# A change to a kernel

A Trainium2 kernel in raw Bass. Each change is traced through the code before it is run; then its result is given, and at the end why.

## The inputs

From the reference program:

~~~python
D_MODEL = 1024
BATCH = 1
SEQ = 256
DEPTH = 2
DEC_BATCH = 8
DEC_SEQ = 8
PAST_LEN = 1024
PAGE_SIZE = 128
HEAD_DIM = 64
N_MIX_HEADS = D_MODEL // HEAD_DIM
A_HEADS = 6
B_HEADS = 5
C_HEADS = N_MIX_HEADS - A_HEADS - B_HEADS
C_DK = 64
C_DV = HEAD_DIM
D_MIX = (A_HEADS + B_HEADS) * HEAD_DIM + C_HEADS * C_DV
D_FF = 2816
MOBA_BLOCK = 256
MOBA_TOPK = 3
MOBA_Q_BLOCK = 16
FOX_Q_BLOCK = 128
HGRN_CHUNK = 64
ROPE_THETA = 10000.0
FOX_BIAS_INIT = 2.0
EPS = 1e-6
NEG_BIG = -1e30
IN_SPLIT_SIZES = (A_HEADS * HEAD_DIM,) * 3 + (B_HEADS * HEAD_DIM,) * 3 + (B_HEADS,) + (C_HEADS * C_DK, C_HEADS * C_DK, C_HEADS * C_DV, C_HEADS * C_DV)
D_IN = sum(IN_SPLIT_SIZES)
kernel_name = 'hymba_moba_fox_hgrn2_macaron_step'
~~~

The reference program's inputs, by name, type and shape:

~~~text
x_prompt: float32 [1, 256, 1024]
x_sample: float32 [8, 8, 1024]
cache_moba_k: float32 [2, 80, 128, 6, 64]
cache_moba_v: float32 [2, 80, 128, 6, 64]
cache_fox_k: float32 [2, 80, 128, 5, 64]
cache_fox_v: float32 [2, 80, 128, 5, 64]
cache_fox_logf: float32 [2, 80, 128, 5]
state_hgrn: float32 [2, 8, 5, 64, 64]
page_table: int32 [8, 8]
norm_ffn1_g: float32 [2, 1024]
ffn1_w_gate: float32 [2, 1024, 2816]
ffn1_w_up: float32 [2, 1024, 2816]
ffn1_w_down: float32 [2, 2816, 1024]
norm_mix_g: float32 [2, 1024]
w_in: float32 [2, 1024, 3397]
fox_f_bias: float32 [2, 5]
hgrn_lb_logits: float32 [2, 320]
hgrn_norm_g: float32 [2, 64]
w_out: float32 [2, 1024, 1024]
norm_ffn2_g: float32 [2, 1024]
ffn2_w_gate: float32 [2, 1024, 2816]
ffn2_w_up: float32 [2, 1024, 2816]
ffn2_w_down: float32 [2, 2816, 1024]
norm_final_g: float32 [1024]
~~~

## The kernel

This version passes the check below. Parts that the changes do not touch are left out, as marked.

~~~python
import itertools
from contextlib import ExitStack
import numpy as np
import concourse.bass as bass
from concourse import mybir
F32 = mybir.dt.float32
F32R = mybir.dt.float32r
I32 = mybir.dt.int32
U32 = mybir.dt.uint32
ALU = mybir.AluOpType
ACT = mybir.ActivationFunctionType
AX = mybir.AxisListType
ds = bass.ds
D, SEQ, DEPTH, DB, DS = 1024, 256, 2, 8, 8
PAST, PAGE = 1024, 128
HD, AH, BH, CH = 64, 6, 5, 5
FF = 2816
NS = DB * DS
NT = SEQ + NS
KT_D = D // 128
FT = FF // 128
NPG = PAST // PAGE
NPOOL = DB * NPG * 5 // 4
BLK = 256
NBLK = PAST // BLK
EPS, NEG = 1e-6, -1e30
SCALE = HD ** -0.5
AW, BW = AH * HD, BH * HD
NH = AH + BH
ROWS = 112
# ... lines 31 to 54 left out
KEY_OUTS, VALUE_OUTS = (0, 2), (1, 3)
# ... lines 56 to 61 left out
GU, DOWN, WIN, WOUT = FT // 2, 6, WIN_CHUNKS // 2, 4
OFF = {"ffn1": 0, "down1": GU, "win": GU + DOWN, "wout": GU + DOWN + WIN,
       "ffn2": GU + DOWN + WIN + WOUT, "down2": 2 * GU + DOWN + WIN + WOUT}
USES = 2 * GU + 2 * DOWN + WIN + WOUT
# ... lines 66 to 89 left out
    half = HD // 2
# ... lines 91 to 127 left out
BLOCKS = DB * NBLK
def ring_units():
    order = []
    for L in range(DEPTH):
# ... lines 132 to 152 left out
END0 = LEVEL0 + 9
RING = 3
# ... lines 155 to 159 left out
    reads, previous, done, last = {}, {}, {}, {}
    for name in ring_units():
        bank, act = ring_bank(*name), read_by_act(name)
# ... lines 163 to 165 left out
        last[bank] = name
# ... lines 167 to 170 left out
        self.eng, self.sem, self.base, self.n = eng, sem, 0, 0
# ... lines 172 to 176 left out
    def link(self, ins):
        self.mark(ins)
        self.catch_up()
# ... lines 180 to 185 left out
def trunk(nc, a, outs):
    ctx = ExitStack()
    with ctx:
        def sb(name, shape, dt=F32, into=ctx):
            return into.enter_context(nc.sbuf_tensor(name, shape, dt))
        def sem(name):
            return ctx.enter_context(nc.semaphore(name))
        X = sb("X", [128, KT_D * NT + 64])
        xt = lambda k: X[:, k * NT:(k + 1) * NT]
        K = sb("K", [128, NC_COLS])
        cst = lambda name: K[:, C[name][0]:C[name][0] + C[name][1]]
# ... lines 197 to 200 left out
        pages = sb("pages", [1, DB * NPG], I32)
# ... lines 202 to 206 left out
        sqsum = sb("sqsum", [128, NT])
        rstd = sb("rstd", [128, NT])
        tmp = [sb(f"tmp{j}", [128, NT]) for j in range(4)]
        with ExitStack() as r8:
            key_pages = sb("key_pages", [128, 4, 768], F32, r8)
            weight_rows = sb("weight_rows", [ROWS, PAST], F32, r8)
        raw = [sb(f"raw{s}", [128, 8, 256]) for s in range(2)]
        with ExitStack() as r9:
            keys_t = [sb(f"keys_t{n}", [128, 12, 128], F32, r9) for n in range(2)]
            weight_cols = sb("weight_cols", [128, 9, ROWS], F32, r9)
        whi, wlo = [sb("whi0", [128, 8, 256], F32R)], [sb("wlo0", [128, 8, 256], F32R)]
        with ExitStack() as r0:
            whi.append(sb("whi1", [128, 8, 256], F32R, r0))
            wlo.append(sb("wlo1", [128, 8, 256], F32R, r0))
        idle = sb("idle", [128, 2 * 8 * 256])
        with ExitStack() as r1:
# ... lines 223 to 234 stand in the diff
        toks = sb("toks", [128, 5 * 384])
        tok = lambda tt: tokp[:, tt, :] if tt < 2 else toks[:, :]
        tokf = sb("tokf", [128, 3, BH])
        with ExitStack() as r6:
            oh = sb("oh", [128, 8, NT], F32R, r6)
            ol = sb("ol", [128, 8, NT], F32R, r6)
# ... lines 241 to 246 stand in the diff
        minus_max = sb("minus_max", [ROWS, DB, NBLK + 1])
        masked_max = sb("masked_max", [ROWS, NBLK + 1])
# ... lines 249 to 252 left out
        page_column = b[0][0:DB * NPG, 0:1 + DEPTH].bitcast(I32)
# ... lines 254 to 268 left out
        past_of = past[:, :].rearrange("p (l h b g) -> p l b g h", l=DEPTH, h=BH, b=DB)
# ... lines 270 to 273 left out
        PS = ctx.enter_context(nc.psum_tensor("PS", [128, 8, 512], F32))
# ... lines 275 to 278 left out
        wout_in = sem("wout_in")
# ... lines 280 to 300 left out
        rows_turned, rows_copied_dve, rows_copied_act = sem("rows_turned"), sem("rows_copied_dve"), sem("rows_copied_act")
        prompt_scores_ready, prompt_probs_ready, prompt_probs_turned, prompt_probs_copied, prompt_out_ready, prompt_out_copied, prompt_max_ready, prompt_exp_ready, prompt_scores_read = (
            sem(n) for n in ("prompt_scores_ready", "prompt_probs_ready", "prompt_probs_turned", "prompt_probs_copied", "prompt_out_ready", "prompt_out_copied",
                             "prompt_max_ready", "prompt_exp_ready", "prompt_scores_read"))
# ... lines 305 to 311 left out
        k_in = [sem(f"k_in{j}") for j in range(4)]
        v_in = [sem(f"v_in{j}") for j in range(NPG)]
        read_act = [sem(f"read_act{j}") for j in range(RING)]
# ... lines 315 to 319 left out
        keys_turned, block_scores_done, block_max_ready, row_max_ready, weights_ready = (
            sem(n) for n in ("keys_turned", "block_scores_done", "block_max_ready", "row_max_ready", "weights_ready"))
        products_cleared, forget_copied = sem("products_cleared"), sem("forget_copied")
        past_in, new_max_ready, new_weights_ready, factors_ready, weights_scaled = (
            sem(n) for n in ("past_in", "new_max_ready", "new_weights_ready", "factors_ready", "weights_scaled"))
# ... lines 325 to 327 left out
            sem(n) for n in ("x_turned", "gains_turned", "gains_ready", "past_logf_turned", "past_sums_ready", "later_pages_ready"))
        past_sums_copied = sem("past_sums_copied")
# ... lines 330 to 336 stand in the diff
        wu = [a["ffn1_w_up"], a["ffn2_w_up"]]
        wd = [a["ffn1_w_down"], a["ffn2_w_down"]]
        gu_v = lambda w: w.rearrange("l (k p) n -> p (l k) n", p=128)
        def tile_done(eng, j, first_ready, n, s, use):
            if j == 0:
                eng.wait_ge(first_ready, n + 1)
            else:
                eng.wait_ge(w_free[s], use + 2)
# ... lines 345 to 347 left out
        def _(sp):
            def fill(s, use, parts):
                sp.wait_ge(split_done[s], use + 1)
                for n, (dst, src) in enumerate(parts):
                    ins = sp.dma_start(dst, src)
                    ins.then_inc(raw_in[s], 16 if len(parts) == 2 else 32)
# ... lines 354 to 357 left out
            def down_chunks(f, L):
                wdv = wd[f].rearrange("l (k p) n -> p (l k) n", p=128)
                with sp.Fori(0, 2) as m:
                    for n in range(6):
                        dp, kk = divmod(n, 3)
                        nk = 8 if kk < 2 else FT - 16
                        fill(n % 2, L * USES + OFF[f"down{f + 1}"] + m * 3 + n // 2,
                             [(raw[n % 2][:, 0:nk, :], wdv[:, ds(L * FT + kk * 8, nk), ds(m * 512 + dp * 256, 256)])])
# ... lines 366 to 376 stand in the diff
                sp.dma_start(x_rows[n], xp[n]).then_inc(x_in[n], 16)
            sp.dma_start(x_rows[2][0:NS, :], a["x_sample"].rearrange("b t d -> (b t) d")).then_inc(x_in[2], 16)
            gu_chunk(0, 0, 0)
            sp.dma_start(pages[:, :], a["page_table"].rearrange("(o b) n -> o (b n)", o=1)).then_inc(page_table_in, 16)
            sp.dma_start(K[:, 128:], a["consts"][:, 128:]).then_inc(tables_in, 16)
            sp.wait_ge(page_table_in, 16)
            for L in range(DEPTH):
# ... lines 384 to 387 left out
                for c in range(WIN_CHUNKS):
                    s = c % 2
                    parts, second = [], None
                    for j in range(min(2, WIN_TILES - 2 * c)):
                        cols, _ = TILES[2 * c + j]
                        w = 128 // len(cols)
                        parts.append((raw[s][:, :, 128 * j:128 * j + w], winv[:, ds(L * 8, 8), cols[0]:cols[0] + w]))
                        if len(cols) == 2:
                            second = raw[s][:, :, 128 * j + 64:128 * j + 128], winv[:, ds(L * 8, 8), cols[1]:cols[1] + 64]
                    fill(s, L * USES + OFF["win"] + c // 2, parts)
                    if second is not None:
# ... lines 399 to 447 stand in the diff
                    nh = 2 - p0 // 64
                    sp.dma_start(outs["hgrn_state_prompt"][ds(L, 1), 0, hs:hs + nh, :, :].rearrange("l h d e -> (l h d) e"),
                                 prompt_state[p0:128, j, :]).then_inc(out_st, 16)
                    sp.dma_start(outs["hgrn_state_sample"][ds(L, 1), :, hs:hs + nh, :, :].rearrange("l b h d e -> (l h d) b e"),
                                 states[p0:128, j, :, :]).then_inc(out_st, 16)
                sp.wait_ge(keys_turned, (L + 1) * BLOCKS * 3)
# ... lines 454 to 459 left out
                for s, w in ((0, wg[0]), (1, wu[0])):
                    fill(s, L * USES + USES, [(raw[s][:, :, :], gu_v(w)[:, ds(nl * 8, 8), 0:256])])
            for n in range(3):
                sp.wait_ge(y_copied_act, n + 1)
                sp.wait_ge(y_copied_dve, n + 1)
                rows = 128 if n < 2 else NS
                r0 = 0 if n < 2 else 128 - NS
                dst = outs["y_prompt"].rearrange("b (n p) d -> (b n) p d", p=128)[n] if n < 2 else \
# ... lines 468 to 474 stand in the diff
        @block.gpsimd
        def _(pool):
# ... lines 477 to 484 left out
            vmv = a["cache_moba_v"].rearrange("l n p h d -> p (l n) (h d)")
            vfv = a["cache_fox_v"].rearrange("l n p h d -> p (l n) (h d)")
            pool.wait_ge(past_sums_copied, 1)
# ... lines 488 to 519 stand in the diff
            def hi(s, use, nk=8, w=256, halves=0):
                act.wait_ge(raw_in[s], (use + 1) * 32)
                if halves:
                    act.wait_ge(second_half_in[s], halves * 16)
                act.wait_ge(w_free[s], use + 1)
                act.activation(whi[s][:, 0:nk, 0:w], raw[s][:, 0:nk, 0:w], ACT.Copy).then_inc(hi_done[s], 1)
            def norm(w):
# ... lines 527 to 530 left out
                act.activation(rstd[:, :], PS[:, 7, 0:NT], ACT.Sqrt, bias=cst("eps"), scale=1.0 / D).then_inc(rms_ready, 1)
# ... lines 532 to 590 left out
            for L in range(DEPTH):
# ... lines 592 to 601 left out
                for c in range(2, WIN_CHUNKS):
# ... lines 603 to 628 left out
                    if c == 13:
                        copy_rows(7)
                        act.wait_ge(lower_bounds_ready, 1)
                        for j in range(3):
                            act.activation(b[0][:, j * NT:(j + 1) * NT], b[3][:, j * NT:(j + 1) * NT], ACT.Ln,
                                           bias=lbt[:, L, j:j + 1], scale=lbt[:, L, 3 + j:4 + j]).then_inc(rec_logf_ready, 1)
# ... lines 635 to 643 left out
                def block_exp(i):
                    q, n = divmod(i, NBLK)
                    Q = L * DB + q
                    act.wait_ge(block_max_ready, Q * NBLK + n + 1)
                    if Q:
                        act.wait_ge(weights_scaled, 5 * (Q - 1) + n + 1)
                        settle(act)
                    act.activation(weight_rows[:, 256 * n:256 * n + 256], PS[0:ROWS, 3 + n % 2, 256 * (n // 2):256 * (n // 2) + 256], ACT.Exp,
                                   bias=minus_max[:, q, n:n + 1], accum_out=exp_sums[:, q, n:n + 1]).then_inc(weights_ready, 1)
                def new_exp(q):
                    if q == 0:
                        act.wait_ge(new_max_ready, L + 1)
                    act.activation(new_row_all[:, q, :], new_row_all[:, q, :], ACT.Exp, bias=minus_max[:, q, NBLK:NBLK + 1],
                                   accum_out=exp_sums[:, q, NBLK:NBLK + 1]).then_inc(new_weights_ready, 1)
                def block_factors(q):
                    Q = L * DB + q
                    act.wait_ge(row_max_ready, Q + 1)
                    if Q:
# ... lines 662 to 668 stand in the diff
                    act.wait_ge(new_weights_ready, Q + 1)
                    act.wait_ge(factors_ready, Q + 1)
                    settle(act)
                    for n in range(NBLK):
                        act.activation(scaled[n], weight_rows[:, 256 * n:256 * n + 256], ACT.Copy, scale=factors[:, n:n + 1]).then_inc(weights_scaled, 1)
                    act.activation(new_scaled, new_row_all[:, q, :], ACT.Copy, scale=factors[:, NBLK:NBLK + 1]).then_inc(weights_scaled, 1)
                def copy_weights(q):
                    Q = L * DB + q
                    bank = ring_bank(L, "weights", q, 0)
                    act.wait_ge(weights_turned, 3 * Q + 1)
                    if Q:
                        act.wait_ge(value_sums_ready, Q)
                    act.activation(weight_cols[:, 0:4, :], PS[:, bank, 0:4 * ROWS].rearrange("p (g c) -> p g c", g=4), ACT.Copy).then_inc(read_act[bank], 1)
                def prompt_exp(h):
                    for t in range(2):
                        act.wait_ge(prompt_max_ready, L * 2 * NH + 2 * h + t + 1)
                        c0, c1 = ((0, 128), (128, 384))[t]
                        act.activation(probs[h % 4][:, c0:c1], probs[h % 4][:, c0:c1], ACT.Exp,
                                       bias=prob_stats[:, 4 * (h % 4) + t:4 * (h % 4) + t + 1],
# ... lines 688 to 693 left out
                def level_exp(l):
# ... lines 695 to 698 left out
                    act.activation(v[..., 0:h], v[..., 0:h], ACT.Exp, scale=-1.0).then_inc(decays_ready, 1)
                def end_exp():
# ... lines 701 to 704 left out
                    act.activation(b[3][:, :], b[3][:, :], ACT.Exp, scale=-1.0).then_inc(decays_ready, 1)
                def copy_cross():
                    act.wait_ge(level_products_ready, L * 9 + 9)
                    act.activation(a_cross[:, 0:2, :], PS[:, 5, 0:256].rearrange("p (h t) -> p h t", h=2), ACT.Copy).then_inc(cross_products_copied, 1)
                    act.activation(a_cross[:, 2:5, :], PS[:, 6, 0:384].rearrange("p (h t) -> p h t", h=3), ACT.Copy).then_inc(cross_products_copied, 1)
# ... lines 710 to 722 stand in the diff
                    act.wait_ge(prompt_out_copied, L * 6 + 6)
                    act.activation(oh[:, :, 0:SEQ], mixed[:, :, 0:SEQ], ACT.Copy).then_inc(out_hi_ready, 1)
                copy_keys(0, 0)
                copy_keys(0, 2)
# ... lines 727 to 733 stand in the diff
                    if i >= 1:
# ... lines 735 to 739 left out
                    if 1 <= i <= NH:
# ... lines 741 to 743 left out
                    if i == END0 - 2:
                        end_exp()
                    if i == END0:
                        copy_cross()
                    if i == END0 + 3:
                        rec_squares()
                    if i == END0 + 7:
# ... lines 751 to 772 stand in the diff
            act.activation(rstd[:, 0:3], PS[:, 6, 0:3], ACT.Sqrt, bias=cst("eps"), scale=1.0 / D).then_inc(rms_ready, 1)
            act.wait_ge(rstd_ready, DEPTH * 3 + 1)
            for tt in range(3):
                r = Y_ROWS[tt]
                act.wait_ge(y_turned, tt + 1)
                act.activation(P[r, tt * 1024:tt * 1024 + 512], PS[r, tt, :], ACT.Copy, scale=rstd[r, tt:tt + 1]).then_inc(y_copied_act, 1)
        @block.vector
        def _(dve):
# ... lines 781 to 785 left out
            def lo(s, use, nk=8, w=256):
                dve.wait_ge(hi_done[s], use + 1)
                dve.tensor_tensor(wlo[s][:, 0:nk, 0:w], raw[s][:, 0:nk, 0:w], whi[s][:, 0:nk, 0:w].bitcast(F32), ALU.subtract).then_inc(split_done[s], 1)
# ... lines 789 to 791 left out
            def low(w, k, hs, ls):
                dve.wait_ge(xh_ready, w * KT_D + k + 1)
                dve.scalar_tensor_tensor(ls[:, k, :], xt(k), gains[:, w * 8 + k:w * 8 + k + 1], hs[:, k, :].bitcast(F32),
                                         ALU.mult, ALU.subtract).then_inc(xl_ready, 1)
# ... lines 796 to 808 stand in the diff
                    if w == DEPTH * 3:
                        if j == 1:
                            square(k)
# ... lines 812 to 818 stand in the diff
                u0 = L * USES + OFF[f"ffn{f + 1}"]
                def gate(i, j):
                    tile_done(dve, j, gate_ready, L * 2 * GU + f * GU + i, 0, u0 + i)
                    dve.tensor_tensor(tmp[j][:, :], PS[:, j, 0:NT], rstd[:, :], ALU.mult).then_inc(gate_scaled, 1)
                def up(i, j):
# ... lines 824 to 826 left out
                    dve.tensor_tensor(tmp[2 + j][:, :], tmp[j][:, :], PS[:, 2 + j, 0:NT], ALU.mult).then_inc(up_used, 1)
# ... lines 828 to 830 left out
                    link(dve.tensor_tensor(tmp[2 + j][:, :], tmp[2 + j][:, :], rstd[:, :], ALU.mult))
                    link(dve.tensor_scalar(hs, t, 1.0, None, ALU.mult))
                    dve.tensor_tensor(ls, t, hs.bitcast(F32), ALU.subtract).then_inc(h_done, 1)
                def gate_up(i):
                    gate(i, 0)
                    gate(i, 1)
                    lo(0, u0 + i + 1)
# ... lines 838 to 844 stand in the diff
                norm(w0)
# ... lines 846 to 919 left out
            for L in range(DEPTH):
# ... lines 921 to 1015 left out
                for t in range(WIN_TILES):
# ... lines 1017 to 1059 left out
                        rec_keys(0)
                    if t % 2 == 1 and t // 2 + 2 < WIN_CHUNKS:
# ... lines 1062 to 1067 stand in the diff
                rec_keys(1)
                def copy_keys(i, u):
                    bank = ring_bank(L, "keys", i, u)
                    dve.wait_ge(keys_turned, (L * BLOCKS + i) * 3 + u + 1)
                    if L * BLOCKS + i >= 2:
                        dve.wait_ge(block_scores_done, L * BLOCKS + i - 1)
# ... lines 1074 to 1103 left out
                def copy_weights(q):
                    Q = L * DB + q
# ... lines 1106 to 1113 left out
                def scale_outputs(q):
                    Q = L * DB + q
# ... lines 1116 to 1120 left out
                def copy_outputs(q):
                    bank = ring_bank(L, "out", q)
                    dve.wait_ge(outputs_turned, L * DB + q + 1)
                    cols = slice(SEQ + DS * q, SEQ + DS * q + DS)
                    half = slice(0, 64), slice(64, 128)
                    every = lambda r, c, n, w: PS[r, bank, c:c + n * w].rearrange("p (j c) -> p j c", c=w)[:, :, 0:DS]
                    ch.mark(dve.tensor_copy(mixed[half[0], 1:5, cols], every(half[0], 0, 4, 32)))
                    ch.mark(dve.tensor_copy(mixed[half[1], 1:5, cols], every(half[1], 8, 4, 32)))
                    ch.mark(dve.tensor_copy(mixed[half[0], 0:6:5, cols], every(half[0], ROWS + 16, 2, 64)))
                    dve.tensor_copy(mixed[half[1], 0, cols], PS[half[1], bank, ROWS + 48:ROWS + 56]).then_inc(read_dve[bank], 1)
                    dve.wait_ge(*was_read(L, "out", q))
                    ch.catch_up()
                    give(outputs_copied)
# ... lines 1134 to 1273 left out
                def prompt_out_lo():
                    dve.wait_ge(out_hi_ready, L * 2 + 1)
                    dve.tensor_tensor(ol[:, :, 0:SEQ], mixed[:, :, 0:SEQ], oh[:, :, 0:SEQ].bitcast(F32), ALU.subtract).then_inc(out_lo_ready, 1)
                for i in range(BLOCKS):
# ... lines 1278 to 1286 left out
                        take_diagonal()
                    if LEVEL0 + 2 <= i <= LEVEL0 + 8:
# ... lines 1289 to 1296 stand in the diff
                        copy_prompt_state()
                    if i == END0 + 4:
                        sample_states()
                    if i + 1 < BLOCKS:
# ... lines 1301 to 1315 left out
                    if i == END0 - 1:
                        end_keys()
                    if i == END0 + 1:
                        spread()
                    if i == END0 + 6:
# ... lines 1321 to 1345 stand in the diff
            dve.reciprocal(rstd[:, 0:3], rstd[:, 0:3]).then_inc(rstd_ready, 1)
            dve.wait_ge(rstd_ready, DEPTH * 3 + 1)
            for tt in range(3):
                r = Y_ROWS[tt]
                dve.wait_ge(y_turned, 3 + tt + 1)
                dve.tensor_scalar(P[r, tt * 1024 + 512:tt * 1024 + 1024], PS[r, 3 + tt, :], rstd[r, tt:tt + 1], None, ALU.mult).then_inc(y_copied_dve, 1)
        @block.tensor
        def _(te):
            ident = cst("ident")
# ... lines 1355 to 1364 left out
            ALLR = slice(0, 128)
# ... lines 1366 to 1370 left out
            def ffn(f, L):
# ... lines 1372 to 1375 left out
                kts = [(k, k, ALLR) for k in range(KT_D)]
# ... lines 1377 to 1395 left out
                def down(m, y_tiles=None):
                    for n in range(6):
# ... lines 1398 to 1401 left out
                        kts = [(k, kk * 8 + k, ALLR) for k in range(8 if kk < 2 else FT - 16)]
# ... lines 1403 to 1450 left out
            for L in range(DEPTH):
# ... lines 1452 to 1535 left out
                def turn_keys(i, u):
                    q, n = divmod(i, NBLK)
                    bank = ring(L, "keys", i, u)
# ... lines 1539 to 1549 stand in the diff
                for u in range(3):
                    turn_keys(0, u)
                turn_rows(14)
                def block_scores(i):
                    q, n = divmod(i, NBLK)
                    Q = L * DB + q
                    for u in range(3):
                        te.wait_ge(*was_read(L, "keys", i, u))
                    if L * BLOCKS + i >= 2:
                        te.wait_ge(weights_ready, L * BLOCKS + i - 1)
# ... lines 1560 to 1566 left out
                def turn_weights(q):
                    Q = L * DB + q
                    for u in range(2):
                        te.wait_ge(weights_scaled, 5 * Q + 2 * u + 2)
# ... lines 1571 to 1575 left out
                    te.wait_ge(weights_scaled, 5 * Q + 5)
                    bank = ring(L, "weights", q, 2)
                    te.transpose(PS[0:NS, bank, 0:ROWS], new_scaled, ident[0:ROWS, 0:ROWS]).then_inc(weights_turned, 1)
                def values(q):
                    Q = L * DB + q
                    for u in range(3):
                        te.wait_ge(*was_read(L, "weights", q, u))
# ... lines 1583 to 1593 stand in the diff
                        te.matmul(PS[groups[g], bank, 0:128], weight_cols[0:NS, NPG, groups[g]], new_value(c)[:, 0:128], start=False, stop=True, skip_group_check=True)
                    for g, (c, to) in enumerate(GROUP_REST):
                        last = te.matmul(PS[groups[g], bank, to:to + 64], weight_cols[0:NS, NPG, groups[g]], new_value(c)[:, 0:64], start=False, stop=True, skip_group_check=True)
# ... lines 1597 to 1627 left out
                def prompt_out(n):
                    pr, hf = divmod(n, 2)
# ... lines 1630 to 1637 left out
                    te.matmul(out[:, 128:256], tok(1)[:, g * 384 + c0:g * 384 + c0 + 64], probs_t[n % 2][:, 256:384], start=False, stop=True,
                              skip_group_check=True).then_inc(prompt_out_ready, 1)
# ... lines 1640 to 1778 left out
                with te.Fori(0, 2) as m:
                    for dp in range(2):
# ... lines 1781 to 1789 stand in the diff
                                last = dense(PS[:, 4 + 2 * dp + j, 0:NT], s, slice(128 * j, 128 * j + 128), (oh, ol), kts, s == 0, s == 1)
                                if j == 1:
                                    last.then_inc(w_free[s], 1)
                                elif s == 1:
# ... lines 1794 to 1823 left out
~~~

## The check

Each version is built for the chip and then run in the instruction-level simulator with its race detector on. The run must end, and the outputs must be finite and agree with the reference within bounds. A version can fail by a data race, a semaphore race, a deadlock, NaN or inf, wrong values, a read of memory that it has not written, or a refusal by the build. The simulator fills memory that was never written with NaN and refuses most reads of bytes that still belong to an earlier tile.

## Change 1, to the kernel above

~~~diff
--- before.py
+++ after.py
@@ -223,12 +223,14 @@
             xh = sb("xh", [128, 9, NT], F32R, r1)
             xl = sb("xl", [128, 9, NT], F32R, r1)
         value_pages = sb("value_pages", [128, NPG, AW + BW])
+        LATE = 5
         sb("value_rest", [128, 18 * NT - NPG * (AW + BW)])
         with ExitStack() as r2:
             hh = sb("hh", [128, FT, NT], F32R, r2)
             hl = sb("hl", [128, FT, NT], F32R, r2)
         P = sb("P", [128, 32 * NT + 64])
         pt = lambda n: P[:, n * NT:(n + 1) * NT]
+        late_pages = P[:, 0:LATE * (AW + BW)].rearrange("p (n c) -> p n c", n=LATE)
         ROW_AT = [384 * n for n in (0, 2, 1, 3, 4)]
         p3 = lambda n: P[:, n * NT:(n + 3) * NT].rearrange("p (j t) -> p j t", j=3)
         tokp = sb("tokp", [128, 2, 5 * 384])
@@ -241,6 +243,8 @@
         b = [sb(f"b{i}", [128, 3 * NT]) for i in range(5)]
         end_keys_t = sb("end_keys_t", [128, 3, 384])
         states = sb("states", [128, 3, DB, 64])
+        early_pages = states[:, :, :, :].rearrange("p j b e -> p (j b e)").rearrange("p (n c) -> p n c", n=2)
+        EARLY = (4, 5)
         new_row_all = sb("new_row_all", [ROWS, DB, NS])
         gate_bias = sb("gate_bias", [ROWS, NBLK + 1])
         gate_sums = sb("gate_sums", [64, 4, NBLK])
@@ -330,7 +334,9 @@
         out_hi_ready, out_lo_ready = sem("out_hi_ready"), sem("out_lo_ready")
         y_turned, y_copied_act, y_copied_dve, f_out = sem("y_turned"), sem("y_copied_act"), sem("y_copied_dve"), sem("y_out")
         first_squares_ready, first_squares_added = sem("first_squares_ready"), sem("first_squares_added")
-        out_tok, out_st = sem("out_tok"), sem("out_state")
+        out_tok, out_keys, out_st = sem("out_tok"), sem("out_keys"), sem("out_state")
+        early_k_in = sem("early_k_in")
+        squares_ready, squares_added = sem("squares_ready"), sem("squares_added")
         block = ctx.enter_context(nc.Block())
         SMALL = DEPTH * 6
         wg = [a["ffn1_w_gate"], a["ffn2_w_gate"]]
@@ -366,11 +372,12 @@
             def wout_chunks(L, m):
                 u = L * USES + OFF["wout"] + m
                 rows = lambda r0, n: a["w_out"][ds(L, 1), r0:r0 + n, ds(m * 256, 256)]
-                fill(0, u, [(raw[0][:, 0:5, :], rows(0, 640).rearrange("l (k p) n -> p (l k) n", p=128))])
+                tiles = lambda r0, n: rows(r0, n).rearrange("l (k p) n -> p (l k) n", p=128)
+                fill(0, u, [(raw[0][:, 0:4, :], tiles(0, 512))])
                 sp.wait_ge(split_done[1], u + 1)
-                sp.dma_start(raw[1][0:64, 0, :], rows(640, 64).rearrange("l p n -> (l p) n")).then_inc(wout_in, 16)
-                fill(1, u, [(raw[1][64:128, 0, :], rows(960, 64).rearrange("l p n -> (l p) n")),
-                            (raw[1][:, 1:3, :], rows(704, 256).rearrange("l (k p) n -> p (l k) n", p=128))])
+                sp.dma_start(raw[1][:, 0:1, :], tiles(512, 128)).then_inc(wout_in, 16)
+                sp.dma_start(raw[1][0:64, 1, :], rows(640, 64).rearrange("l p n -> (l p) n")).then_inc(wout_in, 16)
+                fill(1, u, [(raw[1][64:128, 1, :], rows(960, 64).rearrange("l p n -> (l p) n")), (raw[1][:, 2:4, :], tiles(704, 256))])
             sp.dma_start(K[:, 0:128], a["consts"][:, 0:128]).then_inc(ident_in, 16)
             xp = a["x_prompt"].rearrange("b (n p) d -> (b n) p d", p=128)
             for n in range(2):
@@ -399,49 +406,58 @@
                         sp.dma_start(*second).then_inc(second_half_in[s], 16)
                 kmv = a["cache_moba_k"].rearrange("l n p h d -> p (l n) (h d)")
                 kfv = a["cache_fox_k"].rearrange("l n p h d -> p (l n) (h d)")
+                def load_page(q, pg, to, landed):
+                    page = sp.value_load(pages[0:1, q * NPG + pg:q * NPG + pg + 1], min_val=0, max_val=NPOOL - 1)
+                    sp.dma_start(to[:, 0:AW], kmv[:, ds(page + L * NPOOL, 1), :].rearrange("p a c -> p (a c)")).then_inc(landed, 16)
+                    sp.dma_start(to[:, AW:AW + BW], kfv[:, ds(page + L * NPOOL, 1), :].rearrange("p a c -> p (a c)")).then_inc(landed, 16)
                 def key_page(q, pg):
                     Q, s = L * DB + q, pg % 4
                     if q == 0 and pg < 4:
                         for w in range(2):
                             sp.wait_ge(split_done[w], L * USES + OFF["wout"] + 1)
+                    elif q == 1 and pg < 2:
+                        sp.wait_ge(keys_turned, 3 * (L * BLOCKS) + 2 + pg)
                     else:
                         block, a_ = divmod(Q * NPG + pg - 4, 2)
                         sp.wait_ge(keys_turned, 3 * block + 2 + a_)
-                    page = sp.value_load(pages[0:1, q * NPG + pg:q * NPG + pg + 1], min_val=0, max_val=NPOOL - 1)
-                    sp.dma_start(key_pages[:, s, 0:AW], kmv[:, ds(page + L * NPOOL, 1), :].rearrange("p a c -> p (a c)")).then_inc(k_in[s], 16)
-                    sp.dma_start(key_pages[:, s, AW:AW + BW], kfv[:, ds(page + L * NPOOL, 1), :].rearrange("p a c -> p (a c)")).then_inc(k_in[s], 16)
-                def store_tokens(groups):
+                    load_page(q, pg, key_pages[:, s, :], k_in[s])
+                def store_tokens(groups, stored):
                     for g in groups:
                         op, os, w = TOKEN_OUTS[g]
                         pv = outs[op].rearrange("l b (n p) h d -> p (l b n) (h d)", p=128)
                         sv = outs[os].rearrange("l b t h d -> l (b t) (h d)")
-                        sp.dma_start(pv[:, ds(L * 2, 2), :], tokp[:, 0:2, g * 384:g * 384 + w]).then_inc(out_tok, 16)
-                        sp.dma_start(sv[ds(L, 1), :, :].rearrange("l t c -> (l t) c"), toks[0:NS, g * 384:g * 384 + w]).then_inc(out_tok, 16)
+                        sp.dma_start(pv[:, ds(L * 2, 2), :], tokp[:, 0:2, g * 384:g * 384 + w]).then_inc(stored, 16)
+                        sp.dma_start(sv[ds(L, 1), :, :].rearrange("l t c -> (l t) c"), toks[0:NS, g * 384:g * 384 + w]).then_inc(stored, 16)
                 def load_states():
                     sp.wait_ge(win_used, L * (WIN_TILES + 1) + WIN_TILES + 5)
                     for j, hs in enumerate((0, 2, 3)):
                         sp.dma_start(states[:, j, :, :],
                                      a["state_hgrn"][ds(L, 1), :, hs:hs + 2, :, :].rearrange("l b h d e -> (l h d) b e")
                                      ).then_inc(states_in, 16)
+                if L:
+                    sp.wait_ge(out_st, L * 96)
+                for n, pg in enumerate(EARLY):
+                    load_page(0, pg, early_pages[:, n, :], early_k_in)
                 sp.wait_ge(forget_copied, L + 1)
                 sp.wait_ge(rows_copied_dve, L * 8 + 3)
                 sp.wait_ge(rows_copied_act, L * 7 + 3)
-                store_tokens(KEY_OUTS)
+                store_tokens(KEY_OUTS, out_keys)
                 sp.dma_start(outs["fox_logf_prompt"].rearrange("l b (n p) h -> p (l b n) h", p=128)[:, ds(L * 2, 2), :],
-                             tokf[:, 0:2, :]).then_inc(out_tok, 16)
+                             tokf[:, 0:2, :]).then_inc(out_keys, 16)
                 sp.dma_start(outs["fox_logf_sample"].rearrange("l b t h -> l (b t) h")[ds(L, 1), :, :].rearrange("l t h -> (l t) h"),
-                             tokf[0:NS, 2, :]).then_inc(out_tok, 16)
-                for pg in range(6):
-                    key_page(0, pg)
-                load_states()
-                sp.wait_ge(rows_copied_dve, L * 8 + 6)
-                sp.wait_ge(rows_copied_act, L * 7 + 6)
-                for pg, g in zip((6, 7), VALUE_OUTS):
-                    key_page(0, pg)
-                    store_tokens((g,))
+                             tokf[0:NS, 2, :]).then_inc(out_keys, 16)
+                for pg in range(NPG):
+                    if pg not in EARLY:
+                        key_page(0, pg)
                 for q in range(1, DB):
                     for pg in range(NPG):
                         key_page(q, pg)
+                        if q == 1 and pg % 4 == 3:
+                            sp.wait_ge(rows_copied_dve, L * 8 + 6)
+                            sp.wait_ge(rows_copied_act, L * 7 + 6)
+                            store_tokens((VALUE_OUTS[pg // 4],), out_tok)
+                        if (q, pg) == (3, 3):
+                            load_states()
                 sp.wait_ge(prompt_state_copied, L + 1)
                 sp.wait_ge(sample_states_done, L + 1)
                 for j, (hs, p0) in enumerate(((0, 0), (2, 0), (4, 64))):
@@ -468,7 +484,8 @@
                     outs["y_sample"].rearrange("b t d -> (b t) d")
                 sp.dma_start(dst, P[r0:r0 + rows, n * 1024:(n + 1) * 1024]).then_inc(f_out, 16)
             sp.wait_ge(f_out, 48)
-            sp.wait_ge(out_tok, 10 * 16 * DEPTH)
+            sp.wait_ge(out_tok, 4 * 16 * DEPTH)
+            sp.wait_ge(out_keys, 6 * 16 * DEPTH)
             sp.wait_ge(out_st, 6 * 16 * DEPTH)
             for s in range(2):
                 sp.wait_ge(raw_in[s], 32 * (DEPTH * USES + 1))
@@ -488,32 +505,44 @@
             for L in range(DEPTH):
                 def add_past(i):
                     q, n = divmod(i, NBLK)
-                    if i < 2:
+                    if i < 3:
                         pool.wait_ge(pads_cleared, L + 1)
                     else:
                         pool.wait_ge(keys_turned, 3 * (L * BLOCKS + i - 1))
                     pg = 2 * (n % 2)
-                    pool.tensor_copy(key_pages[:, pg:pg + 2, AW + BW:AW + BW + BH], past_of[:, L, q, 2 * n:2 * n + 2, :]).then_inc(past_in, 1)
-                def load_values(q, half):
-                    for pg in range(4 * half, 4 * half + 4):
+                    to = early_pages if i == 2 else key_pages[:, pg:pg + 2, :]
+                    pool.tensor_copy(to[:, :, AW + BW:AW + BW + BH], past_of[:, L, q, 2 * n:2 * n + 2, :]).then_inc(past_in, 1)
+                def load_page(q, pg, to, landed):
+                    page = pool.value_load(pages[0:1, q * NPG + pg:q * NPG + pg + 1], min_val=0, max_val=NPOOL - 1)
+                    pool.dma_start(to[:, 0:AW], vmv[:, ds(page + L * NPOOL, 1), :].rearrange("p a c -> p (a c)")).then_inc(landed, 16)
+                    pool.dma_start(to[:, AW:AW + BW], vfv[:, ds(page + L * NPOOL, 1), :].rearrange("p a c -> p (a c)")).then_inc(landed, 16)
+                def load_values(q, first, count):
+                    for pg in range(first, first + count):
                         pool.wait_ge(values_used, (L * DB + q) * NPG + pg + 1)
-                        page = pool.value_load(pages[0:1, q * NPG + pg:q * NPG + pg + 1], min_val=0, max_val=NPOOL - 1)
-                        pool.dma_start(value_pages[:, pg, 0:AW], vmv[:, ds(page + L * NPOOL, 1), :].rearrange("p a c -> p (a c)")).then_inc(v_in[pg], 16)
-                        pool.dma_start(value_pages[:, pg, AW:AW + BW], vfv[:, ds(page + L * NPOOL, 1), :].rearrange("p a c -> p (a c)")).then_inc(v_in[pg], 16)
-                add_past(0)
-                add_past(1)
+                        load_page(q, pg, value_pages[:, pg, :], v_in[pg])
+                def load_late_values(first, count):
+                    pool.wait_ge(prompt_scores_ready, (L + 1) * NH)
+                    for pg in range(first, first + count):
+                        load_page(DB - 1, pg, late_pages[:, pg, :], v_in[pg])
+                for i in range(3):
+                    add_past(i)
                 pool.wait_ge(win_used, L * (WIN_TILES + 1) + WIN_TILES + 5)
                 settle(pool)
-                load_values(0, 0)
-                load_values(0, 1)
+                for i, first, count in ((3, 0, 2), (4, 2, 2), (5, 4, 2)):
+                    load_values(0, first, count)
+                    add_past(i)
+                load_values(0, 6, 2)
                 pool.memset(a_blocks[:, :, :], 0.0).then_inc(products_cleared, 1)
-                add_past(2)
                 for i in range(BLOCKS):
                     q, n = divmod(i, NBLK)
-                    if i + 3 < BLOCKS:
+                    if 6 <= i + 3 < BLOCKS:
                         add_past(i + 3)
-                    if n >= 2 and q >= 1:
-                        load_values(q, n - 2)
+                    if n >= 2 and 1 <= q < DB - 1:
+                        load_values(q, 4 * (n - 2), 4)
+                    if n < 2 and q == DB - 2:
+                        load_late_values(3 * n, 3 - n)
+                    if n == 2 and q == DB - 1:
+                        load_values(q, LATE, NPG - LATE)
         @block.scalar
         def _(act):
             ch = Chain(act, scalar_step)
@@ -662,7 +691,7 @@
                         act.wait_ge(weights_scaled, 5 * Q)
                     act.activation(factors[:, :], masked_max[:, :], ACT.Exp, bias=row_stats[:, 0:1]).then_inc(factors_ready, 1)
                     if q == 0:
-                        act.wait_ge(out_tok, (L + 1) * 160)
+                        act.wait_ge(out_keys, (L + 1) * 96)
                     if Q:
                         act.wait_ge(weights_turned, 3 * Q)
                     act.wait_ge(weights_ready, (Q + 1) * NBLK)
@@ -710,13 +739,15 @@
                 def rec_squares():
                     act.wait_ge(rec_out_ready, L + 1)
                     act.activation(b[4][:, :].rearrange("p (j t) -> p j t", j=3), PS[:, 5:8, 0:NT], ACT.Square).then_inc(rec_squares_ready, 1)
-                def rec_rstd():
+                def copy_mean_squares():
                     for j in range(3):
                         bank = ring_bank(L, "squares", j)
                         act.wait_ge(rec_mean_squares_ready, L * 3 + j + 1)
-                        act.activation(b[3][:, j * NT:(j + 1) * NT], PS[:, bank, 0:NT], ACT.Ln, bias=cst("eps"), scale=1.0 / HD).then_inc(read_act[bank], 1)
+                        act.activation(b[3][:, j * NT:(j + 1) * NT], PS[:, bank, 0:NT], ACT.Copy).then_inc(read_act[bank], 1)
+                def rec_rstd():
                     for j in range(3):
                         act.wait_ge(*was_read(L, "squares", j))
+                    ch.link(act.activation(b[3][:, :], b[3][:, :], ACT.Ln, bias=cst("eps"), scale=1.0 / HD))
                     act.activation(b[3][:, :], b[3][:, :], ACT.Exp, scale=-0.5).then_inc(rec_rstd_ready, 1)
                 def prompt_out_hi():
                     act.wait_ge(mixed_ready, L + 1)
@@ -727,7 +758,7 @@
                 for i in range(BLOCKS):
                     q, n = divmod(i, NBLK)
                     if i == END0 + 5:
-                        rec_rstd()
+                        copy_mean_squares()
                     if i + 1 < BLOCKS:
                         copy_keys(i + 1, 0)
                         copy_keys(i + 1, 2)
@@ -751,22 +782,31 @@
                         prompt_out_hi()
                     if n == 1 and q >= 1:
                         copy_weights(q - 1)
+                    if i == END0 + 5:
+                        rec_rstd()
                     if 3 <= i <= NH + 2:
                         copy_probs(i - 3)
                 block_exp(BLOCKS - 1)
                 block_factors(DB - 1)
                 copy_weights(DB - 1)
                 act.wait_ge(block_scores_done, (L + 1) * BLOCKS)
-                hi(0, L * USES + OFF["wout"], 5)
+                hi(0, L * USES + OFF["wout"], 4)
+                act.wait_ge(wout_in, 32 * (L * 4 + 1))
+                hi(1, L * USES + OFF["wout"], 4)
                 act.wait_ge(outputs_copied, (L + 1) * DB)
                 act.activation(oh[:, :, SEQ:NT], mixed[:, :, SEQ:NT], ACT.Copy).then_inc(out_hi_ready, 1)
                 for p in range(4):
                     u = L * USES + OFF["wout"] + p
-                    act.wait_ge(wout_in, 16 * (L * 4 + p + 1))
-                    hi(1, u, 3)
-                    hi(0, u + 1, 5 if p < 3 else 8)
+                    hi(0, u + 1, 4 if p < 3 else 8)
                     for k in (2 * p, 2 * p + 1):
+                        if k % 2 and p < 3:
+                            act.wait_ge(wout_in, 32 * (L * 4 + p + 2))
+                            hi(1, u + 1, 4)
                         split_x(L * 3 + 2, xh, k)
+                        n = L * KT_D + k
+                        if n >= 2:
+                            act.wait_ge(squares_added, n - 1)
+                        act.activation(tmp[k % 2][:, :], xt(k), ACT.Square).then_inc(squares_ready, 1)
                 ffn(1, L, xh if L + 1 < DEPTH else None)
             ch.link(act.activation(junk[:, :], cst("eps"), ACT.Sqrt))
             act.wait_ge(ms_ready, DEPTH * 3 + 1)
@@ -796,13 +836,19 @@
             def square(k):
                 link(dve.tensor_tensor(tmp[2][:, :], xt(k), xt(k), ALU.mult))
                 link(dve.tensor_tensor(sqsum[:, 0:NT], sqsum[:, 0:NT], tmp[2][:, :], ALU.add))
-            def accumulate(w, p, scale, s, use, after):
+            def add_square(n):
+                dve.wait_ge(squares_ready, n + 1)
+                dve.tensor_tensor(sqsum[:, 0:NT], sqsum[:, 0:NT], tmp[n % 2][:, :], ALU.add).then_inc(squares_added, 1)
+                dve.wait_ge(squares_added, n + 1)
+            def accumulate(w, p, scale, s, use, after, squared=None, between=None):
                 for j in range(2):
                     k = 2 * p + j
                     tile_done(dve, j, acc_ready, (w - 1) * 4 + p, s, use)
                     dve.scalar_tensor_tensor(xt(k), PS[:, 4 + k % 4, 0:NT], scale, xt(k), ALU.mult, ALU.add).then_inc(acc_used, 1)
                     dve.wait_ge(acc_used, 4 + (w - 1) * KT_D + k + 1)
-                    if j == 0:
+                    if j == 1 and between is not None:
+                        between()
+                    if j == 0 and squared is None:
                         square(k)
                     if after is not None:
                         low(w, k, *after)
@@ -812,7 +858,9 @@
                             if p == 3:
                                 give(sqsum_ready)
                         dve.tensor_scalar(xt(k), xt(k), gains[:, w * 8 + k:w * 8 + k + 1], None, ALU.mult).then_inc(y_scaled, 1)
-                    if j == 1 and w < DEPTH * 3:
+                    if squared is not None:
+                        add_square(squared + k)
+                    elif j == 1 and w < DEPTH * 3:
                         square(k)
             def ffn(f, L, after):
                 w0 = L * 3 + 2 * f
@@ -838,7 +886,8 @@
                     up(i, 0)
                     up(i, 1)
                 if f == 1:
-                    dve.wait_ge(out_tok, L * 10 * 16 + 10 * 16)
+                    dve.wait_ge(out_tok, L * 64 + 64)
+                    dve.wait_ge(out_keys, L * 96 + 96)
                     dve.wait_ge(out_st, L * 96 + 96)
                 if w0:
                     lo(1, u0)
@@ -1062,6 +1111,9 @@
                         c = t // 2 + 2
                         lo(c % 2, L * USES + OFF["win"] + c // 2, 8, 256 if c < WIN_CHUNKS - 1 else 128)
                     if t == 23:
+                        if L:
+                            dve.wait_ge(out_st, L * 96)
+                        link(dve.memset(early_pages[:, :, AW + BW:], 0.0))
                         link(dve.memset(key_pages[:, :, AW + BW:], 0.0))
                         give(pads_cleared)
                 give(win_used)
@@ -1289,8 +1341,6 @@
                         take(i - LEVEL0 - 1)
                     if n == 3 and q >= 1:
                         scale_outputs(q - 1)
-                    if n == 0 and q >= 2:
-                        copy_outputs(q - 2)
                     if i == END0 + 1:
                         copy_end_keys()
                     if i == END0 + 3:
@@ -1321,25 +1371,27 @@
                         rec_outputs()
                     if n == 1 and q >= 1:
                         copy_weights(q - 1)
+                    if n == 3 and 1 <= q < DB - 1:
+                        copy_outputs(q - 1)
                 q = DB - 1
                 block_stats(BLOCKS - 1)
                 gates(q)
-                prompt_out_lo()
                 copy_outputs(q - 1)
                 norms(q)
                 copy_weights(q)
+                prompt_out_lo()
+                lo(0, L * USES + OFF["wout"], 4)
+                lo(1, L * USES + OFF["wout"], 4)
                 scale_outputs(q)
                 copy_outputs(q)
-                lo(0, L * USES + OFF["wout"], 5)
                 dve.wait_ge(out_hi_ready, L * 2 + 2)
                 dve.tensor_tensor(ol[:, :, SEQ:NT], mixed[:, :, SEQ:NT], oh[:, :, SEQ:NT].bitcast(F32), ALU.subtract).then_inc(out_lo_ready, 1)
                 link(dve.memset(sqsum[:, :], 0.0))
                 settle(dve)
                 for p in range(4):
                     u = L * USES + OFF["wout"] + p
-                    lo(1, u, 3)
-                    lo(0, u + 1, 5 if p < 3 else 8)
-                    accumulate(L * 3 + 2, p, 1.0, 1, u, (xh, xl))
+                    lo(0, u + 1, 4 if p < 3 else 8)
+                    accumulate(L * 3 + 2, p, 1.0, 1, u, (xh, xl), L * KT_D, (lambda: lo(1, u + 1, 4)) if p < 3 else None)
                 give(sqsum_ready)
                 ffn(1, L, (xh, xl) if L + 1 < DEPTH else None)
             dve.wait_ge(rms_ready, DEPTH * 3 + 1)
@@ -1539,11 +1591,15 @@
                     for j in range(4):
                         a_, pr = divmod(4 * u + j, 6)
                         pg = 2 * n + a_
-                        if j == 0 or pr == 0:
-                            te.wait_ge(k_in[pg % 4], ((L * DB + q) * 2 + pg // 4) * 32 + 32)
+                        early = q == 0 and pg in EARLY
+                        if (j == 0 or pr == 0) and early:
+                            te.wait_ge(early_k_in, (L + 1) * 64)
+                        elif j == 0 or pr == 0:
+                            skipped = L + 1 if q or pg > EARLY[-1] else L
+                            te.wait_ge(k_in[pg % 4], ((L * DB + q) * 2 + pg // 4 + 1 - (skipped if pg % 4 < 2 else 0)) * 32)
                         if u == 0 and j == 0:
                             te.wait_ge(past_in, L * BLOCKS + i + 1)
-                        last = te.transpose(PS[:, bank, 128 * j:128 * j + 128], key_pages[:, pg % 4, 128 * pr:128 * pr + 128], ident)
+                        last = te.transpose(PS[:, bank, 128 * j:128 * j + 128], (early_pages[:, pg - EARLY[0], :] if early else key_pages[:, pg % 4, :])[:, 128 * pr:128 * pr + 128], ident)
                     last.then_inc(keys_turned, 1)
                 turn_rows(12)
                 turn_rows(13)
@@ -1583,11 +1639,14 @@
                     bank = ring(L, "values", q)
                     groups = [slice(32 * g, 32 * g + w) for g, w in enumerate(GROUP_ROWS)]
                     for pg in range(NPG):
-                        te.wait_ge(v_in[pg], Q * 32 + 32)
+                        late = q == DB - 1 and pg < LATE
+                        page = (late_pages if late else value_pages)[:, pg, :]
+                        loads = min(q + 2, DB) if pg < LATE and q >= DB - 3 else q + 1
+                        te.wait_ge(v_in[pg], (L * DB + loads) * 32)
                         for g, c in enumerate(GROUP_PAIR):
-                            te.matmul(PS[groups[g], bank, 0:128], weight_cols[:, pg, groups[g]], value_pages[:, pg, c:c + 128], start=pg == 0, stop=False, skip_group_check=True)
+                            te.matmul(PS[groups[g], bank, 0:128], weight_cols[:, pg, groups[g]], page[:, c:c + 128], start=pg == 0, stop=False, skip_group_check=True)
                         for g, (c, to) in enumerate(GROUP_REST):
-                            last = te.matmul(PS[groups[g], bank, to:to + 64], weight_cols[:, pg, groups[g]], value_pages[:, pg, c:c + 64], start=False, stop=False, skip_group_check=True)
+                            last = te.matmul(PS[groups[g], bank, to:to + 64], weight_cols[:, pg, groups[g]], page[:, c:c + 64], start=False, stop=False, skip_group_check=True)
                         last.then_inc(values_used, 1)
                     new_value = lambda c: toks[0:NS, c + (384 if c < AW else 3 * 384 - AW):]
                     for g, c in enumerate(GROUP_PAIR):
@@ -1781,9 +1840,9 @@
                         for s in range(2):
                             chunk(s, L * USES + OFF["wout"] + m * 2 + dp)
                             if s == 0:
-                                kts = [(k, k, ALLR) for k in range(5)]
+                                kts = [(k, k, ALLR) for k in range(4)]
                             else:
-                                kts = [(0, 5, ALLR), (1, 6, ALLR), (2, 7, ALLR)]
+                                kts = [(k, 4 + k, ALLR) for k in range(4)]
                             for j in range(2):
                                 if s == 0:
                                     te.wait_ge(acc_used, L * 24 + 8 + m * 4 + 2 * dp + j + 1)
~~~

### Trace

1. Hunks in order.
- `late_pages` views P columns 0:3520. `early_pages` views all of `states`. New semaphores are `out_keys`, `early_k_in`, `squares_ready` and `squares_added`.
- `wout_chunks` becomes 4+4 tiles, with `wout_in` raised by 32 per chunk.
- SP loads pages 4 and 5 of q=0 early, splits the token stores, and moves `load_states` to (3,3).
- Pool changes `add_past`, page loads and late loads.
- ScalarE changes its `out_keys` wait, `rec_rstd`, `hi(1)` and the squares.
- VectorE changes `add_square`, `between`, `copy_outputs` and the pads.
- TensorE changes its `k_in`/`v_in` counts, page sources and `kts`.

2. Early pages, space and writers. `states` has 3·8·64 = 1536 columns and two pages of 768 fill it. DMAs write 0:704, the memset at t==23 clears 704:768, and `add_past(2)` writes 704:709 after `pads_cleared`. Every transposed byte therefore has a writer. In layer 1 both SP and the memset wait `out_st` ≥ 96, which is 3·2·16 from the state stores. That wait keeps new writes behind the old reads.

3. Can `load_states` overwrite early pages still being read? It follows `key_page(3,3)`: divmod(23,2) = (11,1), hence `keys_turned` ≥ 36. Block 2 finished at 9. Could the late load starve a state reader? `sample_states` runs at END0+4, at least 13 if LEVEL0 is not negative; the other readers are left out.

4. Key slots. For q=0, pages 6 and 7 wait `keys_turned` 5 and 6, the end of block 1's two pages. For q=1, pages 0 and 1 wait 2 and 3, block 0's pages, the last users of slots 0 and 1. Page 2 of q=1 waits 11, for block 3. `add_past(3)` waits 6 and `add_past(4)` waits 9; both cover the previous slot reader.

5. `k_in` counts. Slot 0 gets 15 loads per layer.
- L=0, q=0, pg 0: 1 load, 32.
- q=1, pg 0: 2+0+1−1 = 2.
- L=1, q=0, pg 0: 16+1−1 = 16, the sixteenth load.
- L=1, q=7, pg 4: 30+1+1−2 = 30.
- Slots 2 and 3 subtract nothing: pg 6 gives 2.
- `early_k_in` gets 2·2·16 = 64 per layer, and the wait is (L+1)·64.

Only full totals are used.

6. Late pages and `v_in`. For pg<5, Pool issues q=5's load, the late load for q=7 (at i=24 and 25), then q=6's load. TensorE waits 7 loads for q=5, 8 for q=6 and 8 for q=7. Could q=6's load fill the count of 7 early? It first waits `values_used` from q=5's same page, so no. For pg≥5 the count is q+1. Before q=5, each next load waits for the previous use, so the late load cannot fill q=4's count either.

7. Does `values(5)` wait in a cycle? The late load at i=25 follows `add_past(28)`, which waits `keys_turned` 81, blocks 0 to 26. ScalarE runs `copy_keys(26, ...)` before `copy_weights(5)` at i=25, so block 26 is turned before `values(5)` can run. Block 26 needs `add_past(26)`, issued at i=23. No cycle.

8. Who still reads P[0:3520]? It is exactly 11 tiles of 320. Moba q and k take 3+3 tiles and fox q and k take 2.5+2.5, which would sum to 11. The load waits `prompt_scores_ready` for all 11 heads. The tile placement and the block-score queries are left out, so this is consistent but not fully provable.

9. Pool order at the start. Loads 0–1, `add_past(3)` (6), loads 2–3, `add_past(4)` (9), loads 4–5, `add_past(5)` (12). Each needs only past blocks already supplied. The loop resumes at i=3 with `add_past(6)`, with no gap or duplicate.

10. Token stores. `out_keys` gets 2·2·16+32 = 96 per layer and `out_tok` gets 64; the waits match. ScalarE's wait for `out_keys` before `scaled` cannot hang, since SP issues those stores before `key_page(0,0)`. Were `scaled` in value columns it would race. That definition is left out; the key columns of two prompt tiles offer four pieces of 384 for four 256-wide slices.

11. w_out rows. Slot 0 holds rows 0–511. Slot 1 tile 0 holds 512–639, tile 1 holds 640–703 and 960–1023, tiles 2–3 hold 704–959. `kts` (k, 4+k) matches. `wout_in` waits of 32·(L·4+1), then p+2, match two DMAs per chunk, and `fill` with two parts gives `raw_in` 32.

12. Aliases at the earlier splits. `raw` overlays `key_pages` (3072) and `weight_rows` (1024). raw[1] tiles 0–3 end at 2048+1024 = 3072, short of `weight_rows`. wlo[0] tiles 0–3 also end at 3072, where `weight_cols` starts, so `values(7)` keeps its weights; five tiles would have hit it. `keys_t` readers are finished by the `block_scores_done` wait. whi[1] and wlo[1] overlay `idle`, whose views are left out. If `mixed` lay there, `lo(1)` before `copy_outputs(7)` would damage it; no printed line says so.

13. Squares. ScalarE's n=2 waits `squares_added` 1, and n=8 waits 7, so the slot's previous reader is done. VectorE waits `squares_ready` n+1 and then its own increment, ordering `sqsum`. At p=0: split and square 0, `hi(1,u+1)`, split and square 1. VectorE takes sum 0, accumulates tile 1, runs `lo(1,u+1)`, `low`, then sum 1. The orders agree, and `hi(1)` needs `w_free[1]`, which TensorE raises without VectorE's sum 0 or `lo(1,u+1)`. p=3 skips it, and `ffn` does `lo(1,u0)`.

14. `rec_rstd`. Three copies into b[3], waits through `was_read`, then a linked Ln and Exp: the same formula. It runs at i=END0+5 of ScalarE, before the printed END0+6 position on VectorE.

15. `copy_outputs`. It now runs at n==3 for q 1 to 6, giving 0 to 5; then 6 and 7 after the loop, each once. Can VectorE block TensorE? It already ran `copy_keys` for i+1 and `scale_outputs`. The old position, before the next `copy_keys`, required the turn without that copy. TensorE's exact order is left out, but no cycle shows.

16. All printed counts close. The riskiest new access is the late load into P, closed by the `prompt_scores_ready` wait if the tile placement holds. The residual risk is the earlier write of wlo[1] over `idle`. The forecast is a pass.

Verdict before the run: it passes the check (chance of passing: 77 in 100).

### Result

The version passed the check. It also gave the right result on a Trainium2 chip.

## Why change 1 passed

A near version failed with a semaphore race:

~~~text
SemaphoreRace: PE (I-14371) waits for semaphore $193 v_in0 >= 192, which can be met by Pool (I-4154) (incremented it to 176), Pool (I-4159) (incremented it to 192) and also by Pool (I-4318) (incremented it to 208), Pool (I-4323) (incremented it to 224): on hardware the wait may pass after either.
~~~

From that version to this one:

~~~diff
--- before.py
+++ after.py
@@ -1642,5 +1642,5 @@
                         late = q == DB - 1 and pg < LATE
                         page = (late_pages if late else value_pages)[:, pg, :]
-                        loads = DB if pg < LATE and q >= DB - 2 else q + 1
+                        loads = min(q + 2, DB) if pg < LATE and q >= DB - 3 else q + 1
                         te.wait_ge(v_in[pg], (L * DB + loads) * 32)
                         for g, c in enumerate(GROUP_PAIR):
~~~

The easiest place to break is the count on `v_in[pg]` for pages below `LATE` at q=5. Pool issues q=5's load into `value_pages`, then `load_late_values` at i=24 and 25 starts q=7's load into `late_pages`. The late load's own wait is `prompt_scores_ready`, and the `keys_turned` waits of `add_past` before it in Pool's order do not cover TensorE's use of q=5's values either; it raises the same semaphore.

The near version gave q=5 `q + 1` = 6 loads, 6·32 = 192 in layer 0. The message shows this: the sixth load raises `v_in0` to 176 and 192, the late load to 208 and 224, and nothing orders the late pair after the wait or after the sixth load's increments.

This version's `min(q + 2, DB)` with `q >= DB - 3` asks for 7 loads, 224, the total of both. The next load of that page, q=6's, waits for `values_used`, so it cannot help meet 224. q=6 and q=7 ask for 8 loads, as in the near version.

The message fits the rule that a wait must not be meetable by an increment that it did not count and that is ordered neither after the wait nor after the increments it counted. The Trainium skill's DMA page gives the chip's reason: with two DMAs in flight on one semaphore, a later one's early engine completions can fill the count before the earlier data has landed. The near version on a chip: not run.

The trace in hindsight. The forecast was right. Step 6 decided it: it set out the order of q=5's load, the late load and q=6's load, asked who else could fill the count of 7, and closed that with `values_used`. Its counts of 7, 8 and 8 recount correctly.

Step 8 rested on an inferred placement of tiles in P, step 10 on the unseen definition of `scaled`, step 12 on unseen views of `idle`, and steps 7 and 15 on TensorE's unseen order. The simulator pass shows that no race or cycle arises from these there, and the chip run gave the right result.

When a prefetch into a second buffer raises the same semaphore as the normal load, list for every wait all DMAs that may already be in flight, leaving out any whose increments are ordered after those the wait counts, and check that the awaited count is the full total of them, including for the rounds before the prefetched one.
